# A change to a kernel

A Trainium2 kernel in Tile. Each change is traced through the code before it is run; then its result is given, and at the end why.

## The inputs

From the reference program:

~~~python
D_MODEL = 1024
BATCH = 1
SEQ = 256
DEPTH = 2
D_FF = 2816
NSA_HEADS = 8
NSA_GROUPS = 2
NSA_HPG = NSA_HEADS // NSA_GROUPS
NSA_DH = 64
CMP_BLOCK = 32
CMP_STRIDE = 16
CMP_HIDDEN = 256
SEL_BLOCK = 64
SEL_TOPN = 16
WINDOW = 512
Q_BLOCK = 64
GLA_HEADS = 4
GLA_DK = 128
GLA_DV = 256
GLA_RANK = 16
GLA_TAU = 16.0
GLA_CHUNK = 64
REL_BUCKETS = 32
REL_MAX_DIST = 1024
EPS = 1e-6
NEG = -1e30
W_IN_SPLITS = (
    NSA_HEADS * NSA_DH,
    6 * NSA_GROUPS * NSA_DH,
    3 * NSA_HEADS,
    GLA_HEADS * GLA_DK,
    GLA_HEADS * GLA_DK,
    GLA_HEADS * GLA_DV,
    GLA_RANK,
    GLA_HEADS * GLA_DV,
    2 * D_MODEL,
)
D_IN = sum(W_IN_SPLITS)
kernel_name = "hybrid_nsa_gla_macaron_t5bias"
_drawn_inputs = setup_inputs
def setup_inputs(seed: int = 0) -> dict:
    key = jax.random.key(seed)
    ks = jax.random.split(key, 32)
    f32 = jnp.float32
    L, D = DEPTH, D_MODEL
    def w(k, shape, fan_in):
        return jax.random.normal(k, shape, f32) * fan_in ** -0.5
    def gain(k, shape):
        return 1.0 + 0.05 * jax.random.normal(k, shape, f32)
    return {
        "x": jax.random.normal(ks[0], (BATCH, SEQ, D), f32),
        "rel_table": 0.2 * jax.random.normal(ks[1], (REL_BUCKETS, NSA_HEADS), f32),
        "ffn1_norm": gain(ks[2], (L, D)),
        "ffn1_w_gate": w(ks[3], (L, D, D_FF), D),
        "ffn1_w_up": w(ks[4], (L, D, D_FF), D),
        "ffn1_w_down": w(ks[5], (L, D_FF, D), D_FF),
        "mix_norm": gain(ks[6], (L, D)),
        "w_in": w(ks[7], (L, D, D_IN), D),
        "cmp_pos_k": 0.5 * jax.random.normal(ks[8], (L, CMP_BLOCK, NSA_DH), f32),
        "cmp_pos_v": 0.5 * jax.random.normal(ks[9], (L, CMP_BLOCK, NSA_DH), f32),
        "cmp_k_w1": w(ks[10], (L, CMP_BLOCK * NSA_DH, CMP_HIDDEN), CMP_BLOCK * NSA_DH),
        "cmp_k_w2": w(ks[11], (L, CMP_HIDDEN, NSA_DH), CMP_HIDDEN),
        "cmp_v_w1": w(ks[12], (L, CMP_BLOCK * NSA_DH, CMP_HIDDEN), CMP_BLOCK * NSA_DH),
        "cmp_v_w2": w(ks[13], (L, CMP_HIDDEN, NSA_DH), CMP_HIDDEN),
        "gla_a_w2": w(ks[14], (L, GLA_RANK, GLA_HEADS * GLA_DK), GLA_RANK),
        "gla_a_b": 0.1 * jax.random.normal(ks[15], (L, GLA_HEADS * GLA_DK), f32),
        "gla_out_norm": gain(ks[16], (L, GLA_HEADS * GLA_DV)),
        "w_branch_nsa": w(ks[17], (L, NSA_HEADS * NSA_DH, D), NSA_HEADS * NSA_DH),
        "w_branch_gla": w(ks[18], (L, GLA_HEADS * GLA_DV, D), GLA_HEADS * GLA_DV),
        "w_out": w(ks[19], (L, D, D), D),
        "ffn2_norm": gain(ks[20], (L, D)),
        "ffn2_w_gate": w(ks[21], (L, D, D_FF), D),
        "ffn2_w_up": w(ks[22], (L, D, D_FF), D),
        "ffn2_w_down": w(ks[23], (L, D_FF, D), D_FF),
        "final_norm": gain(ks[24], (D,)),
    }
def setup_inputs(seed=0):
    import zlib
    import numpy as np
    out = dict(_drawn_inputs(seed))
    spreads = {}
    factors = {'cmp_pos_k': 4.106, 'gla_a_b': 2.979}
    for name, (base, spread) in spreads.items():
        noise = np.random.default_rng([zlib.crc32(name.encode()), seed]).standard_normal(out[name].shape)
        drawn = base * np.exp(spread * noise) if base else spread * noise
        out[name] = __import__('jax').numpy.asarray(drawn.astype(out[name].dtype))
    for name, factor in factors.items():
        out[name] = (out[name] * factor).astype(out[name].dtype)
    return out
~~~

## The kernel

This version passes the check below. Parts that the changes do not touch are left out, as marked.

~~~python
import numpy as np
import concourse.bass as bass
import concourse.tile as tile
from concourse import mybir
F32 = mybir.dt.float32
F32R = mybir.dt.float32r
I32 = mybir.dt.int32
AF = mybir.ActivationFunctionType
OP = mybir.AluOpType
AX = mybir.AxisListType
PSUM = bass.MemoryType.PSUM
DRAM = bass.MemoryType.DRAM
P = 128
D = 1024
T = 256
L = 2
FF = 2816
NK = D // P
NFF = FF // P
H = 8
G = 2
DH = 64
NC = 15
HG = 4
DK = 128
DV = 256
EPS = 1e-6
NEG = -1e30
N_RAW = 3
N_SPLIT = 3
LEAD = 2
SLOW = 1
class Weights:
    def __init__(self, nc, pools, chunks):
        self.nc, self.pools, self.chunks = nc, pools, chunks
        self.raw, self.split = {}, {}
        self.n_load = self.n_take = 0
        self.at = (0, 0)
        self.n_prep = (-1, 1)
        self.cast_done = []
    def load(self, n):
        while self.n_load < min(n, len(self.chunks)):
            ap, rows, cols = self.chunks[self.n_load]
            t = self.pools["raw"].tile([P, 2048], F32, name=f"raw{self.n_load}", tag="raw")
# ... lines 45 to 53 left out
    def cast(self):
        c, part = self.at
        if c >= len(self.chunks):
            return
        self.load(c + 1)
        _, rows, cols = self.chunks[c]
        if part == 0:
            self.split[c] = tuple(
                self.pools["w"].tile([P, 2048], F32R, name=f"w{x}{c}", tag=f"w{x}") for x in "hl"
            )
        wh, wl = self.split[c]
        cut = (rows + 1) // 2 * cols
        s = slice(0, cut) if part == 0 else slice(cut, rows * cols)
        self.nc.scalar.activation(wh[:, s], self.raw[c][:, s], AF.Copy)
        self.cast_done.append((c, part, s))
        self.at = (c, 1) if part == 0 else (c + 1, 0)
    def prep(self):
        self.cast()
        if not self.cast_done:
            return
        c, part, s = self.cast_done.pop(0)
        wh, wl = self.split[c]
        self.nc.vector.tensor_sub(wl[:, s], self.raw[c][:, s], wh[:, s].bitcast(F32))
        self.n_prep = (c, part)
        if part == 1:
            del self.raw[c]
            self.load(c + 1 + N_RAW)
    def take(self):
        c = self.n_take
        self.n_take += 1
        while self.n_prep < (c, 1):
            self.prep()
        _, rows, cols = self.chunks[c]
        wh, wl = self.split.pop(c)
        return tuple(x[:, : rows * cols].rearrange("p (r c) -> p r c", c=cols) for x in (wh, wl))
class Trunk:
    def __init__(self, tc, a, out):
        self.tc, self.nc, self.a, self.out = tc, tc.nc, a, out
        self.pct = {}
    def bank(self, name, tag="sd"):
        return self.ps[tag].tile([P, 512], F32, name=name, tag=tag)
    def t4(self, name, dt=F32):
        return self.pt4.tile([P, 1024], dt, name=name, tag="t4")
    def t2(self, name, dt=F32):
        return self.pt2.tile([P, 512], dt, name=name, tag="t2")
    def small(self, shape, name, bufs=2):
        return self.psm.tile(shape, F32, name=f"{name}_{self.uid()}", tag=name, bufs=bufs)
    def mm3(self, out, lh, ll, rh, rl, first, last):
        mm = self.nc.tensor.matmul
        mm(out, lh, rh, start=first, stop=False, skip_group_check=True)
        mm(out, lh, rl, start=False, stop=False, skip_group_check=True)
        mm(out, ll, rh, start=False, stop=last, skip_group_check=True)
    def mm2(self, b, lh, ll, x, first, last):
        mm = self.nc.tensor.matmul
        mm(b, lh, x[2], start=first, stop=False, skip_group_check=True)
        mm(b[:, 0:T], ll, x[0], start=False, stop=last, skip_group_check=True)
    def halves(self, o, b):
        self.nc.scalar.activation(o, b[:, T : 2 * T], AF.Copy)
        self.nc.vector.tensor_add(o, b[:, 0:T], o)
    def splits(self, name, n):
        out = []
        for i in range(0, n, 2):
            t = self.t4(f"{name}{i}_{self.uid()}", F32R)
            out += [(t[:, o : o + T], t[:, o + T : o + 2 * T], t[:, o : o + 2 * T]) for o in (0, 512)]
        return out
    def mm(self, out, l, r, first=True, last=True):
        self.nc.tensor.matmul(out, l, r, start=first, stop=last, skip_group_check=True)
    def post_x(self, j, gain):
        self.split_x(j, gain)
        self.square(j)
    def split_x(self, j, gain):
        nc = self.nc
        x = self.x[j]
        nc.scalar.activation(self.xh[j], x, AF.Copy, scale=gain)
        nc.vector.scalar_tensor_tensor(
            self.xl[j], x, gain, self.xh[j].bitcast(F32), op0=OP.mult, op1=OP.subtract
        )
    def square(self, j):
        sq = self.psq.tile([P, T], F32, name=f"sq{self.uid()}", tag="sq" if j else "acc")
        self.nc.scalar.activation(sq, self.x[j], AF.Square)
        if j == 0:
            self.acc = sq
        else:
            self.nc.vector.tensor_add(self.acc, self.acc, sq)
    def uid(self):
        self._uid = getattr(self, "_uid", 0) + 1
        return self._uid
    def stat(self):
        self.st = self.bank(f"st{self.uid()}")
        for tt in range(2):
            self.mm(self.st[:, tt : tt + 1], self.acc[:, tt * P : tt * P + P], self.ones, tt == 0, tt == 1)
    def rstd_col(self):
        nc = self.nc
        ms = self.small([P, 2], "ms")
        nc.vector.tensor_scalar(ms, self.st[:, 0:2], 1.0 / D, EPS, op0=OP.mult, op1=OP.add)
        self.rs = self.small([P, 2], "rs")
        nc.gpsimd.tensor_tensor(self.rs, ms, self.mhalf[:, 0:2], op=OP.pow)
    def rstd_row(self):
        nc = self.nc
        b = self.bank(f"rb{self.uid()}")
        for tt in range(2):
            self.mm(b[:, tt * P : tt * P + P], self.rs[:, tt : tt + 1].to_broadcast([P, P]), self.ident)
        self.rbc = self.prb.tile([P, T], F32, name=f"rbc{self.uid()}", tag="rbc")
        nc.vector.tensor_copy(self.rbc, b[:, 0:T])
    def pair(self, ps, n0, n1, wh, wl, ks=range(NK)):
        for n in range(n0, n1):
            for k in ks:
                r = n * NK + k
                self.mm3(ps[:, n * T : n * T + T], wh[:, r], wl[:, r], self.xh[k], self.xl[k],
                         n == 0 and k == 0, k == NK - 1)
    def lead_pair(self, ps, wh, wl, stat=True):
        for k in range(NK - 1):
            for n in range(2):
                r = n * NK + k
                self.mm3(ps[:, n * T : n * T + T], wh[:, r], wl[:, r], self.xh[k], self.xl[k],
                         n == 0 and k == 0, False)
        k = NK - 1
        for n in range(2):
            r = n * NK + k
            self.mm3(ps[:, n * T : n * T + T], wh[:, r], wl[:, r], self.xh[k], self.xl[k], False, True)
        if stat:
            self.stat()
            self.rstd_col()
    def final_x(self, j):
        if j == 0:
            self.fin = [[self.bank(f"fin{t}{e}") for e in range(2)] for t in range(2)]
        xg = self.xg.pop(j)
        for tt in range(2):
            self.nc.tensor.transpose(self.fin[tt][j // 4][:, j % 4 * P : j % 4 * P + P], xg[:, tt * P : tt * P + P], self.ident)
    def ffn(self, l, f, next_gain, hook=None):
        nc, W = self.nc, self.W
        start = l == 0 and f == 0
        hs = []
        lows = []
        def gate(i, b):
            u = self.t2(f"u{self.uid()}")
            g = u[:, 0:T]
            self.halves(g, b)
            nc.vector.tensor_mul(g, g, self.rbc)
            nc.scalar.activation(g, g, AF.Silu)
            return u
        def gate2(u):
            nc.vector.tensor_mul(u[:, 0:T], u[:, 0:T], self.rbc)
        def up(i, u, b):
            if i % 2 == 0:
                hs.extend(self.splits("h", 2))
            h = u[:, T : 2 * T]
            self.halves(h, b)
            nc.vector.tensor_mul(h, u[:, 0:T], h)
            nc.scalar.activation(hs[i][0], h, AF.Copy)
            lows.append((hs[i][1], h, hs[i][0].bitcast(F32)))
        def low():
            nc.vector.tensor_sub(*lows.pop(0))
        wait = None
        for i in range(NFF):
            wh, wl = W.take()
            bs = [self.bank(f"ff{self.uid()}") for _ in range(2)]
            if i == 0:
                for k in range(NK):
                    for n in range(2):
                        r = n * NK + k
                        self.mm2(bs[n], wh[:, r], wl[:, r], self.xx[k], k == 0, k == NK - 1)
                if not start:
                    self.stat()
                    self.rstd_col()
                    W.prep()
                W.prep()
                wait = bs
                continue
            for k in range(NK):
                self.mm2(bs[0], wh[:, k], wl[:, k], self.xx[k], k == 0, k == NK - 1)
            if i == 1:
                if start:
                    self.stat()
                    self.rstd_col()
                    self.constants()
                else:
                    self.rstd_row()
                    u0 = gate(0, wait[0])
                    gate2(u0)
                    up(0, u0, wait[1])
            if not (i == 1 and start):
                u = gate(i, bs[0])
            W.prep()
            if not (i == 1 and start):
                gate2(u)
            for k in range(NK):
                self.mm2(bs[1], wh[:, NK + k], wl[:, NK + k], self.xx[k], k == 0, k == NK - 1)
            if i == 1 and start:
                self.rstd_row()
                u0 = gate(0, wait[0])
                W.prep()
                gate2(u0)
                up(0, u0, wait[1])
                u = gate(i, bs[0])
                W.prep()
                gate2(u)
                up(i, u, bs[1])
            else:
                up(i, u, bs[1])
                W.prep()
                if start and i == 0:
                    W.prep()
            low()
            if hook:
                hook(i)
        while lows:
            low()
        for j in range(NK):
            b = self.bank(f"dn{self.uid()}", "mm")
            for half in range(2):
                wh, wl = W.take()
                for r in range(11):
                    k = half * 11 + r
                    self.mmx(j, b, wh[:, r], wl[:, r], hs[k], k == 0, k == NFF - 1)
                if half == 0 or j < NK - 1:
                    W.prep()
                    W.prep()
                if next_gain is None and half == 0 and j > 0:
                    self.final_x(j - 1)
            self.add_half(j, b)
            if next_gain is None:
                self.square(j)
                xg = self.t2(f"xg{j}")[:, 0:T]
                nc.vector.tensor_scalar(xg, self.x[j], self.final[:, j : j + 1], None, op0=OP.mult)
                self.xg[j] = xg
            else:
                self.post_x(j, next_gain[:, j : j + 1])
        W.prep()
        W.prep()
    def mmx(self, j, b, lh, ll, x, first, last):
        if j < NK - 1:
            self.mm2(b, lh, ll, x, first, last)
        else:
            self.mm3(b[:, 0:T], lh, ll, x[0], x[1], first, last)
    def add_half(self, j, b):
        for s in (slice(0, T), slice(T, 2 * T))[: 2 if j < NK - 1 else 1]:
            self.nc.vector.scalar_tensor_tensor(self.x[j], b[:, s], 0.5, self.x[j], op0=OP.mult, op1=OP.add)
    def mixer(self, l, next_gain):
        nc, W = self.nc, self.W
        gens = []
        def slot():
            self.n_slot = getattr(self, "n_slot", 0) + 1
            for g in list(gens):
                try:
                    next(g)
                except StopIteration:
                    gens.remove(g)
        def T_pair(evac):
            wh, wl = W.take()
            ps = self.bank(f"mm{self.uid()}", "mm")
            for n in range(2):
                self.pair(ps, n, n + 1, wh, wl, range(0, 4))
                slot()
                self.pair(ps, n, n + 1, wh, wl, range(4, 8))
                if n == 1:
                    evac(ps)
                W.prep()
                slot()
        def scaled(out, ps, c=None):
            i0 = ps.rearrange("p (n t) -> p n t", n=2)
            r = self.rbc.unsqueeze(1).broadcast_to([P, 2, T])
            if c is None:
                nc.vector.tensor_tensor(out, i0, r, op=OP.mult)
            else:
                nc.vector.scalar_tensor_tensor(out, i0, c, r, op0=OP.mult, op1=OP.mult)
        wh, wl = W.take()
        ps = self.bank(f"mm{self.uid()}", "mm")
        self.lead_pair(ps, wh, wl)
        for x in range(3, 8):
            self.load_w1(l, x // 4, x % 4)
        W.prep()
        W.prep()
        kvs = self.t4(f"kvs{l}")
        kk = kvs[:, 0:512].rearrange("p (b t) -> p b t", b=2)
        vs = kvs[:, 512:1024].rearrange("p (t n) -> p t n", t=2)
        q = self.t4(f"q{l}").rearrange("p (i t) -> p i t", i=4)
        alr = self.small([P, 2, 16], "alr", 1)
        gth = self.small([P, 2, 24], "gth", 1)
        gat = self.small([P, 2, 4, 2, 2], "gat", 1)
        gcmp = self.small([P, 2, 8], "gcmp", 1)
        vb_ps = [self.bank(f"vg{self.uid()}") for _ in range(2)]
        for half in range(2):
            wh, wl = W.take()
            for tt in range(2):
                for r in range(4):
                    k = half * 4 + r
                    s = slice(tt * P, tt * P + P)
                    self.mm3(vb_ps[tt][:, 0:296], self.xh[k][:, s], self.xl[k][:, s], wh[:, r], wl[:, r],
                             k == 0, k == NK - 1)
            if half == 0:
                self.rstd_row()
                kc = self.t2(f"kc{l}")
                scaled(kc.rearrange("p (n t) -> p n t", n=2), ps)
                def cmp():
                    yield from self.compress(l, kc)
                    while not q_done:
                        yield
                    self.pct[l] = yield from self.cmp_probs(l, q, gcmp)
                q_done = []
                gens.append(cmp())
                rs2 = self.small([P, 2], "rs2")
                nc.vector.tensor_scalar(rs2, self.rs, 0.5, None, op0=OP.mult)
            W.prep()
            W.prep()
            slot()
        for tt in range(2):
            rc = self.rs[:, tt : tt + 1]
            b = vb_ps[tt]
            nc.vector.tensor_scalar(vs[:, tt], b[:, 0:256], rc, None, op0=OP.mult)
            nc.vector.tensor_scalar(alr[:, tt], b[:, 280:296], rc, None, op0=OP.mult)
            nc.scalar.activation(gth[:, tt], b[:, 256:280], AF.Tanh, scale=rs2[:, tt : tt + 1])
        for tt in range(2):
            g4 = gth[:, tt].rearrange("p (g i b) -> p b i g", g=2, i=4)
            for b in range(2):
                nc.vector.tensor_scalar(gat[:, b, :, :, 1 - tt], g4[:, b + 1], 1.0, None, op0=OP.add)
            nc.vector.tensor_scalar(
                gcmp[:, 1 - tt], gth[:, tt].rearrange("p (h b) -> p b h", b=3)[:, 0], 1.0, None, op0=OP.add
            )
        gla = {}
        qs = [self.t4(f"qs{g}{l}", F32R).rearrange("p (i t) -> p i t", i=4) for g in range(2)]
        kh = self.t4(f"kh{l}", F32R).rearrange("p (g b t) -> p g b t", g=2, b=2)
        kl = self.t4(f"kl{l}", F32R).rearrange("p (g b t) -> p g b t", g=2, b=2)
        hi = [slice(0, 64), slice(64, 128)]
        def k_evac(ps):
            scaled(kk, ps)
            nc.gpsimd.memset(kl.rearrange("p g b t -> p (g b t)").bitcast(F32), 0.0)
            for g in range(2):
                for r in (hi[g], hi[1 - g]):
                    nc.scalar.activation(kh[r, g], kk[hi[g]], AF.Copy)
            def later():
                yield
                for g in range(2):
                    nc.vector.tensor_sub(kl[hi[g], g], kk[hi[g]], kh[hi[g], g].bitcast(F32))
            gens.append(later())
        def q_evac(i):
            def go(ps):
                o = q[:, i : i + 2]
                scaled(o, ps, DH ** -0.5)
                for g in range(2):
                    nc.scalar.activation(qs[g][hi[g], i : i + 2], o[hi[g]], AF.Copy)
                def later():
                    yield
                    for g in range(2):
                        nc.vector.tensor_sub(qs[g][hi[1 - g], i : i + 2], o[hi[g]], qs[g][hi[g], i : i + 2].bitcast(F32))
                gens.append(later())
            return go
        T_pair(k_evac)
        T_pair(q_evac(0))
# ... lines 403 to 410 left out
        def side():
            yield
            yield
            yield
            yield from self.attend(l, q, qs, kh, kl, vs, gat, gcmp)
            yield from self.gla_gates(l, alr, gla)
            yield from self.gla_mid(l, qr, kr, gla)
            print("att,gates,mid", self.n_slot)
            yield from self.gla_out(l, qr, vb, rr, gla)
            print("out", self.n_slot)
# ... lines 421 to 426 left out
        for h in range(HG):
            wh, wl = W.take()
            b = self.bank(f"mm{self.uid()}", "mm")
            for tt in range(2):
                for k in range(NK):
                    s = slice(tt * P, tt * P + P)
                    self.mm3(b[:, tt * DV : tt * DV + DV], self.xh[k][:, s], self.xl[k][:, s], wh[:, k], wl[:, k],
                             k == 0 and tt == 0, k == NK - 1)
                    if k == 3:
                        slot()
                W.prep()
                if tt == 1:
                    for t2 in range(2):
                        nc.scalar.activation(vb[t2][:, h * DV : h * DV + DV], b[:, t2 * DV : t2 * DV + DV], AF.Copy,
                                             scale=self.rs[:, t2 : t2 + 1])
                slot()
        def r_evac(i):
            def go(ps):
                o = rr[i // 2][:, i % 2 * 2 : i % 2 * 2 + 2]
                scaled(o, ps)
                th = self.t2(f"rt{self.uid()}").rearrange("p (n t) -> p n t", n=2)
                nc.scalar.activation(th, o, AF.Tanh, scale=0.5)
                def later():
                    yield
                    nc.vector.scalar_tensor_tensor(o, th, 1.0, o, op0=OP.add, op1=OP.mult)
                gens.append(later())
            return go
        for i in range(4):
            T_pair(r_evac(i))
# ... lines 456 to 459 left out
            def gm_evac(ps, i=i):
                o = gm[i // 2][:, i % 2 * 2 : i % 2 * 2 + 2]
                scaled(o, ps)
                nc.scalar.activation(o, o, AF.Tanh, scale=0.5)
# ... lines 464 to 468 left out
        def merge_evac(j, b):
            if j % 2 == 0:
                y.extend(self.splits("y", 2))
            u = self.t2(f"ym{self.uid()}")
            for n in range(2):
                s = slice(n * T, n * T + T)
                nc.vector.scalar_tensor_tensor(u[:, s], gm[2 * n + j // 4][:, j % 4], 1.0, b[:, s], op0=OP.add, op1=OP.mult)
            nc.vector.tensor_add(u[:, 0:T], u[:, 0:T], u[:, T : 2 * T])
            nc.scalar.activation(y[j][0], u[:, 0:T], AF.Copy)
            return y[j][1], u[:, 0:T], y[j][0].bitcast(F32)
        for j in range(NK):
            wh, wl = W.take()
# ... lines 481 to 485 left out
            if j < NK - 1:
                W.prep()
            nc.vector.tensor_sub(*low)
            W.prep()
            if j == NK - 1:
                W.prep()
        for i in range(4):
            wh, wl = W.take()
            for n in range(2):
# ... lines 495 to 499 left out
                if j < NK - 1:
                    W.prep()
                self.post_x(j, next_gain[:, j : j + 1])
        W.prep()
    def load_w1(self, l, kv, i):
        t = self.t4(f"w1_{l}{kv}{i}")
        self.nc.gpsimd.dma_start(t, self.a["w1"][l, kv, :, i * 1024 : i * 1024 + 1024])
        self.w1[l, kv, i] = t.rearrange("p (j n) -> p j n", n=256)
    def compress(self, l, kc):
# ... lines 509 to 511 left out
        for v in range(2):
            for g in range(2):
                rows = slice(64 * g, 64 * g + 64)
                nc.scalar.activation(kt[0:64, v, g, :], kc[rows, v * T : v * T + T], AF.Copy)
                nc.scalar.activation(kt[64:128, v, g, 0 : T - 1], kc[rows, v * T + 1 : v * T + T], AF.Copy)
            yield
        for v in range(2):
# ... lines 519 to 540 left out
        h4 = self.t2(f"h4{l}")
        nc.scalar.activation(h4, hb, AF.Copy)
        yield
        yield
# ... lines 545 to 563 left out
        for g in range(2):
            for e in range(2):
                self.mm(vbk[0:NC, 64 * g : 64 * g + 64], sl[:, 2 + e, g * NC : g * NC + NC], self.w2[:, l, 1, e, :],
                        e == 0 and g == 0, e == 1)
        self.kcm = self.small([P, 2 * NC], "kcm", 1)
        vcm = self.small([16, P], "vcm", 1)
        nc.vector.memset(self.kcm, 0.0)
        for g in range(2):
            rows = slice(64 * g, 64 * g + 64)
            nc.scalar.activation(self.kcm[rows, g * NC : g * NC + NC], kb[rows, 0:NC], AF.Copy, scale=0.5)
        nc.scalar.activation(vcm[0:NC, :], vbk[0:NC, 0:P], AF.Copy, scale=0.5)
        yield
        yield
        rp = self.bank(f"rp{l}")
        self.mm(rp[0:120, 0:P], self.rep[0:NC, :], vcm[0:NC, :])
        self.vblk = self.psm.tile([P, 512], F32, name=f"vblk{l}", tag="vblk", bufs=1)
# ... lines 580 to 585 left out
    def gla_gates(self, l, alr, out):
# ... lines 587 to 590 left out
        at = self.at3
        for r in (0, 64):
            nc.scalar.activation(at[r : r + 16], tp[0:16, 0:T], AF.Copy)
        nc.vector.tensor_sub(at[32:48], tp[0:16, 0:T], at[0:16].bitcast(F32))
        yield
        yield
        yield
        A, B = self.t4(f"ga{l}"), self.t4(f"gb{l}")
        for i in range(2):
            zb = self.bank(f"z{i}{l}")
            for n in range(2):
                h = 2 * i + n
                self.mm(zb[:, n * T : n * T + T], self.aw3[:, l, h * DK : h * DK + DK], at, n == 0)
            for n in range(2):
                h = 2 * i + n
# ... lines 606 to 614 left out
        C, E = self.t4(f"gc{l}"), self.t4(f"ge{l}")
# ... lines 616 to 631 left out
    def gla_mid(self, l, qr, kr, g):
# ... lines 633 to 649 left out
        for tt in range(2):
            tb = self.bank(f"tb{tt}{l}")
            for h in range(HG):
                s = slice(h * T + tt * P, h * T + tt * P + P)
                nc.tensor.transpose(tb[:, h * P : h * P + P], g["ebl"][:, s], self.ident)
            nc.scalar.activation(kst[:, tt * 512 : tt * 512 + 512], tb, AF.Copy)
            yield
        yield
        g["kst"] = kst
    def gla_out(self, l, qd, vb, rr, g):
# ... lines 660 to 662 left out
        def state(h):
            S = self.t4(f"S{h}{l}")
# ... lines 665 to 675 left out
        def outs(h):
            S = states.pop(h)
# ... lines 678 to 696 left out
            for tt in range(2):
                s = slice(tt * DV, tt * DV + DV)
                nc.scalar.activation(on[:, s], ob[:, s], AF.Copy, scale=rs[:, tt : tt + 1])
            return on
        def back(h, on):
            tb = self.bank(f"ot{h}{l}")
# ... lines 703 to 715 left out
            t4 = t.rearrange("p (n x t) -> p n x t", n=2, x=2)
            nc.scalar.activation(t4[:, :, 0], u, AF.Copy, scale=0.5)
            return t4[:, :, 1], u, t4[:, :, 0].bitcast(F32)
        def low(o, u, oh):
            nc.vector.scalar_tensor_tensor(o, u, 0.5, oh, op0=OP.mult, op1=OP.subtract)
        def head(h):
            state(h)
            yield
            yield
            on = yield from outs(h)
            yield
            yield
            lo = back(h, on)
            yield
            low(*lo)
        heads, n = [], 0
        while heads or n < 4 * HG:
            if n % 4 == 0 and n < 4 * HG:
                heads.append(head(n // 4))
            n += 1
# ... lines 736 to 741 left out
    def attend(self, l, q, qs, kh, kl, vs, gat, gcmp):
        nc = self.nc
        nxt = {}
        def scores(i, b):
            def biased(L, mx, g, x, src):
                h = 4 * g + i
                s, bias = ((slice(0, 256), self.bias[:, h, :]), (slice(256, 384), self.bias[:, h, P:T]))[x]
                nc.vector.tensor_tensor_reduce(L[:, s], src, bias, scale=1.0, scalar=-3e38, op0=OP.add, op1=OP.max,
                                               accum_out=mx[:, 2 * g + x : 2 * g + x + 1])
            S = []
# ... lines 752 to 763 left out
            if b == 0:
                for g in range(2):
                    o = S0[:, g * T : g * T + T].rearrange("p (b s) -> p b s", b=2)
                    for n, k in enumerate((kh, kl)):
                        self.mm(o, qs[g][:, i, 0:P], k[:, g, :, 0:P], g == 0 and n == 0, n == 1)
                for y in range(2):
                    L, m = (Ls, mx) if y == 0 else nxt[1]
# ... lines 771 to 773 left out
            nc.vector.tensor_scalar(nm, mx, -1.0, None, op0=OP.mult)
            return Ls, nm
        def exps(Ls, nm):
            sm = self.small([P, 4], "sm", 3)
            for g in range(2):
                for x, s in enumerate((slice(0, 256), slice(256, 384))):
                    n = slice(2 * g + x, 2 * g + x + 1)
                    nc.scalar.activation(Ls[g][:, s], Ls[g][:, s], AF.Exp, bias=nm[:, n], accum_out=sm[:, n])
            return sm
        def scale(i, b, Ls, sm):
            rc = self.small([P, 4], "rc", 3)
            nc.vector.reciprocal(rc, sm)
            nc.vector.scalar_tensor_tensor(rc, rc, 0.5, gat[:, b, i].rearrange("p g t -> p (g t)"), op0=OP.mult, op1=OP.mult)
            for g in range(2):
                nc.vector.tensor_scalar(Ls[g][:, 0:256], Ls[g][:, 0:256], rc[:, 2 * g : 2 * g + 1], None, op0=OP.mult)
                nc.vector.tensor_scalar(Ls[g][:, 256:384], Ls[g][:, 256:384], rc[:, 2 * g + 1 : 2 * g + 2], None, op0=OP.mult)
        def turn(Ls):
            pts = []
            for g in range(2):
                tb = self.bank(f"pt{self.uid()}")
                nc.tensor.transpose(tb[:, 0:P], Ls[g][:, 256:384], self.ident)
                nc.tensor.transpose(tb[:, P:T], Ls[g][:, 0:P], self.ident)
                nc.tensor.transpose(tb[:, T : T + P], Ls[g][:, P:T], self.ident)
                pt = self.t2(f"PT{self.uid()}")
                nc.scalar.activation(pt[:, 0:384], tb[:, 0:384], AF.Copy)
                pts.append(pt)
            return pts
        def values(i, b, pts, O):
            for g in range(2):
                o = O[64 * g : 64 * g + 64]
                v = slice(b * P + 64 * g, b * P + 64 * g + 64)
                self.mm(o[:, 0:T], vs[:, 0, v], pts[g][:, 0:T], b == 0, False)
                self.mm(o[:, P:T], vs[:, 1, v], pts[g][:, T : T + P], False, False)
        units = [(i, b) for i in range(4) for b in range(2)]
        live = {}
        O = None
        last = None
        for n in range(len(units) + 2):
            if n >= 2:
                i, b = units[n - 2]
                if b == 0:
                    O = self.bank(f"O{i}{l}")
                values(i, b, live[n - 2]["pts"], O)
                if b == 1:
# ... lines 818 to 820 left out
                    self.mm(O[:, 0:T], self.vblk[0:120, i * P : i * P + P], pct[0:120, :], False, True)
                    nc.scalar.activation(self.oa[i][0], O[:, 0:T], AF.Copy)
                    last = (self.oa[i][1], O[:, 0:T], self.oa[i][0].bitcast(F32))
                del live[n - 2]
# ... lines 825 to 843 left out
    def cmp_probs(self, l, q, gcmp):
# ... lines 845 to 849 left out
        for x, tt in enumerate((1, 0)):
            for i in range(4):
                n = (x * 4 + i) * 2 * NC
                self.mm(sb[:, n : n + 2 * NC], q[:, i, tt * P : tt * P + P], self.kcm, x == 0 and i == 0)
            if x == 0:
                yield
# ... lines 856 to 875 left out
        yield
        yield
        tb = self.bank(f"ct{l}")
        for x, tt in ((1, 0), (0, 1)):
            nc.tensor.transpose(tb[0:120, tt * P : tt * P + P], pc[:, x].rearrange("p h c -> p (h c)"), self.ident)
        pct = self.small([P, T], "pct", 1)
        nc.scalar.activation(pct[0:120, :], tb[0:120, 0:T], AF.Copy)
        yield
        return pct
    def go(self):
        from contextlib import ExitStack
        nc, tc, a = self.nc, self.tc, self.a
        with ExitStack() as st:
            pool = lambda n, b, **k: st.enter_context(tc.tile_pool(name=n, bufs=b, **k))
            cp = pool("const", 1)
            self.psm = pool("small", 2)
            self.psq = pool("sq", 1)
            self.prb = pool("rb", 2)
            self.pt4 = pool("t4", 15)
            self.pt2 = pool("t2", 9)
            pools = dict(raw=pool("raw", N_RAW), w=pool("w", N_SPLIT))
            self.ps = dict(mm=pool("psm", 2, space=PSUM), sd=pool("pss", 6, space=PSUM))
            dr = pool("dram", 1, space=DRAM)
            st.enter_context(tc.manual_schedule())
            chunks = []
            for l in range(L):
                def ffn_chunks(f):
                    for i in range(NFF):
                        chunks.append((a["gu"][l, f, i], 16, P))
                    for i in range(16):
                        chunks.append((a["wd"][l, f, i], 11, P))
                ffn_chunks(0)
                wt = [(a["wt"][l, i], 16, P) for i in range(20)]
                vg = [(a["vg"][l, i], 4, 296) for i in range(2)]
                vbc = [(a["vb"][l, i], 8, 256) for i in range(4)]
                chunks += wt[:1] + vg + wt[1:8] + vbc + wt[8:]
                chunks += [(a["wb"][l, i], 12, P) for i in range(8)]
                chunks += [(a["wo"][l, i], 16, P) for i in range(4)]
                ffn_chunks(1)
            self.W = W = Weights(nc, pools, chunks)
            self.xs = cp.tile([P, NK, T], F32, name="xs")
            self.x = [self.xs[:, j, :] for j in range(NK)]
            xs = [cp.tile([P, 2 * T], F32R, name=f"xs{j}") for j in range(NK)]
            self.xx = [(t[:, 0:T], t[:, T : 2 * T], t) for t in xs]
            self.xh, self.xl = [x[0] for x in self.xx], [x[1] for x in self.xx]
            self.xg = {}
            self.w1 = {}
            sm = cp.tile([P, 80], F32, name="sm")
            nc.scalar.dma_start(sm, a["sm"])
            first = pools["raw"].tile([P, 2048], F32, name="raw0", tag="raw")
            view = lambda t, p: t.rearrange("p (n k c) -> p n k c", n=2, k=NK)[:, :, 2 * p : 2 * p + 2, :]
            for p in range(4):
                nc.sync.dma_start(self.xs[:, 2 * p : 2 * p + 2, :], a["x"][:, 2 * p : 2 * p + 2, :])
                nc.sync.dma_start(view(first, p), view(a["gu"][0, 0, 0], p))
            W.n_load = 1
            warm = self.small([P, 2], "warm", 1)
            nc.vector.memset(warm, 0.0)
            nc.scalar.activation(warm, warm, AF.Silu)
            idle = self.t2("idle")
            nc.vector.memset(idle, 0.0)
            wb = self.bank("wb")
            for _ in range(2):
                self.mm(wb, idle[:, 0:P], idle)
            gain = lambda l, n: sm[:, (l * 3 + n) * 8 : (l * 3 + n) * 8 + 8]
            self.final = sm[:, 48:56]
            self.gon = sm[:, 56:72]
            self.gab = sm[:, 72:80]
            cst = cp.tile([P, 672], F32, name="cst")
            W.load(2)
            nc.sync.dma_start(cst[:, 0:128], a["cst"][:, 0:128])
            W.load(N_RAW)
            self.ident = cst[:, 0:128]
            self.smask = cst[:, 128:384]
            self.sel = cst[:, 384:416]
            self.rep = cst[:, 416:536]
            self.bdm = cst[:, 536:544]
            self.flip = cst[:, 544:672]
            self.brev = []
            self.ones = cp.tile([P, 1], F32, name="ones")
            self.mhalf = cp.tile([P, 8], F32, name="mhalf")
            nc.vector.memset(self.ones, 1.0)
            nc.vector.memset(self.mhalf, -0.5)
            w0 = W.split[0] = tuple(pools["w"].tile([P, 2048], F32R, name=f"w{x}0", tag=f"w{x}") for x in "hl")
            for p in range(4):
                for j in (2 * p, 2 * p + 1):
                    self.split_x(j, gain(0, 0)[:, j : j + 1])
                nc.scalar.activation(view(w0[0], p), view(first, p), AF.Copy)
                nc.vector.tensor_sub(view(w0[1], p), view(first, p), view(w0[0], p).bitcast(F32))
            w1 = W.split[1] = tuple(pools["w"].tile([P, 2048], F32R, name=f"w{x}1", tag=f"w{x}") for x in "hl")
            for s in (slice(0, 512), slice(512, 1024)):
                nc.scalar.activation(w1[0][:, s], W.raw[1][:, s], AF.Copy)
                nc.vector.tensor_sub(w1[1][:, s], W.raw[1][:, s], w1[0][:, s].bitcast(F32))
            W.at, W.n_prep = (1, 1), (1, 0)
            W.load(1 + N_RAW)
            sq = [self.t4(f"sq{x}") for x in range(2)]
            for x in range(2):
                xx = self.xs[:, 4 * x : 4 * x + 4, :]
                nc.gpsimd.tensor_mul(sq[x].rearrange("p (j t) -> p j t", j=4), xx, xx)
            def constants():
                nc.gpsimd.dma_start(cst[:, 128:672], a["cst"][:, 128:672])
                self.cmask = cp.tile([P, P], I32, name="cmask")
                nc.gpsimd.dma_start(self.cmask, a["cmask"])
                self.pos = cp.tile([P, L, 2, 16], F32, name="pos")
                nc.gpsimd.dma_start(self.pos, a["pos"])
                self.w2 = cp.tile([P, L, 2, 2, 64], F32, name="w2")
                nc.gpsimd.dma_start(self.w2, a["w2"])
                self.aw3 = cp.tile([80, L, 512], F32R, name="aw3")
                self.at3 = cp.tile([80, T], F32R, name="at3")
                nc.gpsimd.memset(self.at3.bitcast(F32), 0.0)
                awr = self.t4("awr")
                nc.gpsimd.memset(awr[0:80], 0.0)
                for r in (0, 32, 64):
                    nc.gpsimd.dma_start(awr[r : r + 16].rearrange("p (l n) -> p l n", l=L), a["aw2"])
                self.awr = awr
                rel = self.rel = cp.tile([33, 8], F32, name="rel")
                nc.gpsimd.dma_start(rel, a["rel"])
                hot = self.hot = self.t2("hot")
                nc.gpsimd.dma_start(hot[0:33, 0:383], a["hot"])
                self.bias = cp.tile([P, H, T], F32, name="bias")
                self.att = [cp.tile([P, 512], F32, name=f"att{i}") for i in range(2)]
                for t in self.att:
                    nc.gpsimd.memset(t, 0.0)
            self.constants = constants
            W.cast()
            nc.vector.tensor_add(sq[0], sq[0], sq[1])
            nc.vector.tensor_add(sq[0][:, 0:512], sq[0][:, 0:512], sq[0][:, 512:1024])
            self.acc = self.psq.tile([P, T], F32, name="acc0", tag="acc")
            nc.vector.tensor_add(self.acc, sq[0][:, 0:256], sq[0][:, 256:512])
            W.prep()
            def bias_hook(i):
                if i == 5:
                    fb = self.bank("fb")
                    self.mm(fb[0:8, 0:383], self.rel, self.hot[0:33, 0:383])
                    aw3 = self.aw3.rearrange("p l n -> p (l n)")
                    nc.scalar.activation(aw3, self.awr[0:80], AF.Copy)
                    nc.vector.tensor_sub(aw3[64:80], self.awr[64:80], aw3[64:80].bitcast(F32))
                    fs = self.t2("fs")
                    nc.scalar.activation(fs[0:8, 0:383], fb[0:8, 0:383], AF.Copy)
                    fd = dr.tile([8, 383], F32, name="fd")
                    nc.gpsimd.dma_start(fd, fs[0:8, 0:383])
                    f = fd[:]
                    for x in range(2):
                        t = self.t4(f"brev{x}")
                        nc.gpsimd.dma_start(t.rearrange("p (h s) -> p h s", h=4), bass.AP(
                            tensor=f.tensor, offset=f.offset + 383 * 4 * x, ap=[[1, P], [383, 4], [1, T]]))
                        self.brev.append(t)
                if i in (10, 12, 14, 16):
                    x, y = divmod((i - 10) // 2, 2)
                    b = self.bank(f"bf{x}{y}")
                    self.mm(b, self.flip, self.brev[x][:, 512 * y : 512 * y + 512])
                    nc.scalar.activation(
                        self.bias[:, 4 * x + 2 * y : 4 * x + 2 * y + 2, :].rearrange("p h s -> p (h s)"), b, AF.Copy)
            for l in range(L):
                def hook(i, l=l):
                    if l == 0:
                        bias_hook(i)
                    if i == NFF - 1:
                        for x in range(3):
                            self.load_w1(l, 0, x)
                self.ffn(l, 0, gain(l, 1), hook)
                self.mixer(l, gain(l, 2))
                self.ffn(l, 1, gain(l + 1, 0) if l + 1 < L else None)
            self.stat()
            self.rstd_col()
            self.final_x(NK - 1)
            for tt in range(2):
                for e in range(2):
                    o = self.t2(f"out{tt}{e}")
                    b = self.fin[tt][e]
                    if e == 0:
                        nc.scalar.activation(o, b, AF.Copy, scale=self.rs[:, tt : tt + 1])
                    else:
                        nc.vector.tensor_scalar(o, b, self.rs[:, tt : tt + 1], None, op0=OP.mult)
                    nc.sync.dma_start(self.out[tt, :, e * 512 : e * 512 + 512], o)
def _bucket(n):
    exact = 16
    nf = np.maximum(n, 1).astype(np.float32)
    r = np.log(nf / np.float32(exact)) / np.float32(np.log(1024 / exact)) * np.float32(32 - exact)
    return np.where(n < exact, n, np.minimum(exact + r.astype(np.int32), 31))
def _constants():
    cst = np.zeros((P, 672), np.float32)
    cst[:, 0:128] = np.eye(P)
    cst[:, 128:384] = np.arange(T) % 64 != 0
    cst[:, 544:672] = np.eye(P)[::-1]
    for r in range(P):
        cst[r, 384 + r % 32] = 1
    for h in range(H):
        for c in range(NC):
            cst[c, 416 + h * NC + c] = 1
            cst[h * NC + c, 536 + (h % 4) * 2 + h // 4] = 1
    j, i = np.arange(P)[:, None], np.arange(P)[None]
    cmask = ((j // 64 == i // 64) & (i >= j)).astype(np.int32)
    hot = np.zeros((33, 383), np.float32)
    d = 255 - np.arange(256)
    hot[_bucket(d), np.arange(256)] = 1
    hot[32, 256:] = NEG
    return cst, cmask, hot
def _layout(i):
    c = np.ascontiguousarray
    cst, cmask, hot = _constants()
    tiles = lambda w: w.reshape(w.shape[0] // P, P, -1)
    a = dict(cst=cst, cmask=cmask, hot=hot)
    a["x"] = c(np.asarray(i["x"])[0].T.reshape(NK, P, T).transpose(1, 0, 2))
    v = {k: np.asarray(x) for k, x in i.items()}
    pj = lambda g: g.reshape(-1, P).T
    a["sm"] = c(np.concatenate(
        [pj(v[n][l]) for l in range(L) for n in ("ffn1_norm", "mix_norm", "ffn2_norm")]
        + [pj(v["final_norm"])] + [pj(v["gla_out_norm"][l]) for l in range(L)]
        + [pj(v["gla_a_b"][l]) for l in range(L)], axis=1))
    a["pos"] = c(np.stack([v["cmp_pos_k"], v["cmp_pos_v"]], 1).reshape(L, 2, 16, 2, 64).transpose(3, 4, 0, 1, 2).reshape(P, L, 2, 16))
    a["w1"] = c(np.stack([v["cmp_k_w1"], v["cmp_v_w1"]], 1).reshape(L, 2, 16, P, 256).transpose(0, 1, 3, 2, 4).reshape(L, 2, P, 4096))
    a["w2"] = c(np.stack([v["cmp_k_w2"], v["cmp_v_w2"]], 1).reshape(L, 2, 2, P, 64).transpose(3, 0, 1, 2, 4))
    a["aw2"] = c(v["gla_a_w2"].transpose(1, 0, 2))
    a["rel"] = c(np.concatenate([v["rel_table"], np.ones((1, H), np.float32)], 0))
    gu, wd = [], []
    for l in range(L):
        for f in (1, 2):
            g = np.stack([v[f"ffn{f}_w_gate"][l], v[f"ffn{f}_w_up"][l]])
            gu.append(g.reshape(2, NK, P, NFF, P).transpose(3, 2, 0, 1, 4).reshape(NFF, P, 2048))
            w = v[f"ffn{f}_w_down"][l].reshape(2, 11, P, NK, P)
            wd.append(w.transpose(3, 0, 2, 1, 4).reshape(16, P, 11 * P))
    a["gu"] = c(np.stack(gu).reshape(L, 2, NFF, P, 2048))
    a["wd"] = c(np.stack(wd).reshape(L, 2, 16, P, 11 * P))
    wt, vg, vb, wb, wo = [], [], [], [], []
    perm = np.concatenate([np.concatenate([np.arange(64) + 64 * x, np.arange(64) + 64 * (4 + x)]) for x in range(4)])
    for l in range(L):
        w = v["w_in"][l]
        kv = lambda n: w[:, 512 + 128 * n : 640 + 128 * n]
        cols = np.concatenate(
            [kv(0), kv(1), kv(2), kv(4), w[:, perm], w[:, 1304:1816], w[:, 1816:2328], w[:, 3368:4392], w[:, 4392:6440]], 1)
        wt.append(cols.reshape(NK, P, 20, 2, P).transpose(2, 1, 3, 0, 4).reshape(20, P, 2048))
        n = np.concatenate([kv(3), kv(5), w[:, 1280:1304], w[:, 3352:3368]], 1)
        vg.append(n.reshape(2, 4, P, 296).transpose(0, 2, 1, 3).reshape(2, P, 4 * 296))
        vb.append(w[:, 2328:3352].reshape(NK, P, 4, 256).transpose(2, 1, 0, 3).reshape(4, P, 2048))
        b = np.concatenate([v["w_branch_nsa"][l][perm], v["w_branch_gla"][l]], 0)
        wb.append(b.reshape(12, P, NK, P).transpose(2, 1, 0, 3).reshape(NK, P, 12 * P))
        wo.append(v["w_out"][l].reshape(NK, P, 4, 2, P).transpose(2, 1, 3, 0, 4).reshape(4, P, 2048))
    for k, x in dict(wt=wt, vg=vg, vb=vb, wb=wb, wo=wo).items():
        a[k] = c(np.stack(x))
    return a
def kernel(**inputs):
    import concourse.bacc as _bacc
    from concourse.bass_utils import run_bass_kernel_spmd as _run
    arrays = _layout(inputs)
    nc = _bacc.Bacc("TRN2", target_bir_lowering=False, num_devices=1)
    aps = {k: nc.dram_tensor(f"in_{k}", x.shape, mybir.dt.from_np(x.dtype), kind="ExternalInput").ap() for k, x in arrays.items()}
    out = nc.dram_tensor("out", (2, P, D), F32, kind="ExternalOutput").ap()
    with tile.TileContext(nc) as tc:
        Trunk(tc, aps, out).go()
    r = _run(nc, [{f"in_{k}": x for k, x in arrays.items()}], core_ids=[0])
    o = r.results[0]["out"]
    return o.reshape(1, T, D)
~~~

## The check

Each version is built for the chip and then run in the instruction-level simulator with its race detector on. The run must end, and the outputs must be finite and agree with the reference within bounds. A version can fail by a data race, a semaphore race, a deadlock, NaN or inf, wrong values, a read of memory that it has not written, or a refusal by the build. The simulator fills memory that was never written with NaN and refuses most reads of bytes that still belong to an earlier tile. Tile gives a tile its slot at its first write; tiles of one tag take their slots in the order in which the code first writes them, while other ready work may be reordered; a deadlock over slots is found when the kernel is built.

## Change 1, to the kernel above

~~~diff
--- before.py
+++ after.py
@@ -252,8 +252,6 @@
             else:
                 up(i, u, bs[1])
                 W.prep()
-                if start and i == 0:
-                    W.prep()
             low()
             if hook:
                 hook(i)
@@ -1003,12 +1001,11 @@
             nc.vector.tensor_add(self.acc, sq[0][:, 0:256], sq[0][:, 256:512])
             W.prep()
             def bias_hook(i):
+                if i < 5:
+                    return
                 if i == 5:
                     fb = self.bank("fb")
                     self.mm(fb[0:8, 0:383], self.rel, self.hot[0:33, 0:383])
-                    aw3 = self.aw3.rearrange("p l n -> p (l n)")
-                    nc.scalar.activation(aw3, self.awr[0:80], AF.Copy)
-                    nc.vector.tensor_sub(aw3[64:80], self.awr[64:80], aw3[64:80].bitcast(F32))
                     fs = self.t2("fs")
                     nc.scalar.activation(fs[0:8, 0:383], fb[0:8, 0:383], AF.Copy)
                     fd = dr.tile([8, 383], F32, name="fd")
@@ -1019,6 +1016,11 @@
                         nc.gpsimd.dma_start(t.rearrange("p (h s) -> p h s", h=4), bass.AP(
                             tensor=f.tensor, offset=f.offset + 383 * 4 * x, ap=[[1, P], [383, 4], [1, T]]))
                         self.brev.append(t)
+                aw3 = self.aw3.rearrange("p l n -> p (l n)")
+                if i == 7:
+                    nc.scalar.activation(aw3, self.awr[0:80], AF.Copy)
+                if i == 8:
+                    nc.vector.tensor_sub(aw3[64:80], self.awr[64:80], aw3[64:80].bitcast(F32))
                 if i in (10, 12, 14, 16):
                     x, y = divmod((i - 10) // 2, 2)
                     b = self.bank(f"bf{x}{y}")
~~~

### Trace

1. The diff, hunk by hunk.
   - `ffn`: removes `if start and i == 0: W.prep()` from the final else branch. This concerns the raw and w tags and the counters `W.at` and `W.n_prep`.
   - `bias_hook`, top: adds `if i < 5: return`.
   - `bias_hook`, i == 5: removes the `aw3` view, the ScalarE copy `awr[0:80]` to `aw3`, and the VectorE subtract on `aw3[64:80]`.
   - `bias_hook`, after that block: builds the view for each i >= 5, copies at i == 7 and subtracts at i == 8. This touches the const tile `aw3` [80, 2, 512] and the t4 tile `awr` [128, 1024].

2. Does losing the `W.prep()` shift the weight pipeline? At i = 0 the loop runs `if i == 0: ... W.prep(); wait = bs; continue`, so the else branch is never reached with i = 0. At i = 1 with `start`, the if branch is taken. At i = 2 and at i = 21 the else branch runs with i nonzero, so the condition was false. The removed line never executed, and the sequence of casts, subtracts, loads and takes is identical.

3. Does the early return skip work? `hook(i)` is reached for i = 1 to 21. For i = 1 to 4 the old body matched neither `i == 5` nor the tuple (10, 12, 14, 16), so it did nothing. The return leaves only `bias_hook`; the caller's `if i == NFF - 1` still issues three `load_w1` calls at i = 21.

4. Is the name `aw3` bound whenever it is used? It is assigned on every call with i >= 5, outside the i == 5 block. Trips: i = 5 runs the fb block, which no longer names `aw3`; i = 6 only builds a view; i = 7 copies; i = 8 subtracts with a view built in the same call; i = 10 does the first flip matmul; i = 21 builds an unused view. `self.aw3` and `self.awr` come from `constants()`, called at i = 1. A view emits no instruction.

5. Are the bytes written before the reads? `awr[0:80]` is zeroed by the GpSimd memset, then rows 0-15, 32-47 and 64-79 are filled by three DMAs, all traced at i = 1. The copy reads 80 partitions by 1024 columns, all written, and writes all of `aw3`, also 80 x 1024. The subtract at i = 8 reads `awr[64:80]` and the copy's `aw3[64:80]`, then overwrites the latter in place. The pair now straddles two hooks, but nothing in trips 7 and 8 writes `aw3` between them. Tile tracks the ScalarE-to-VectorE dependence by tile access, so the distance does not remove the wait.

6. Are the operands legal? Shapes are [80, 1024] for the copy and [16, 1024] for the subtract. All are in SBUF, and both subtract inputs start at partition 64, the same quadrant. That avoids the hang the Trainium skill describes in "VectorE: DVE Perf Modes" for two SBUF inputs in different quadrants.

7. Can holding `awr` three trips longer exhaust the 15 t4 slots? First writes in order:
   - sq0, sq1 and awr are 1 to 3.
   - h for trips 0/1, 2/3 and 4/5 are 4 to 6: `up` at an even i makes a tile before its hook.
   - brev0 and brev1 at i = 5 are 7 and 8.
   - h for 6/7 up to 18/19 are 9 to 15.
   - h for 20/21 is 16, and the three w1 tiles are 17 to 19.

   The sixteenth needs one release: sq0 was last read for `acc`, before trip 0. Of 17 to 19, one can use sq1, one `awr` and one a brev tile. `awr` is last read at i = 8, and brev1 at i = 16, both before i = 21. No cycle arises: neither moved instruction allocates a t4 slot or waits for a tile created later.

8. Do the moved instructions disturb neighbours? At i = 5 ScalarE now goes to the `fs` copy, which waits for the `fb` matmul; its source and the fs-to-fd DMA chain are unchanged. At i = 7 the copy follows `up`'s ScalarE copy of h, and at i = 8 the subtract follows `low()`. Each depends only on earlier work. PSUM tags and t2 counts stay as they were, since neither instruction touches them.

9. Does any reader of `aw3` come before i = 8? The visible reader is `self.mm(zb..., self.aw3[:, l, ...], at, n == 0)` in `gla_gates`, called from `side()` in `mixer(0)`, after all 22 trips. It therefore sees high parts in rows 0-47 and low parts in rows 64-79, as before. Layer 1 does not call `bias_hook`, so the conversion occurs once. Omitted lines of `gla_gates` also run in the mixer, after trip 8.

10. Weighing. The riskiest new access is the i = 8 subtract reading `aw3[64:80]` a trip after its producer; the tracked dependence on the i = 7 copy closes it, and the mixer's later start covers the readers. The removed prep was dead code, and the longer `awr` lifetime ends before its slot is needed. The forecast is that the version passes with the same values.

Verdict before the run: it passes the check (chance of passing: 97 in 100).

### Result

The version passed the check.

## Why change 1 passed

A near version deadlocked:

~~~text
DeadlockException: Deadlock detected!
Tile wh51_2922 (needed by I-2924, InstActivation from kernel.py::67) is waiting for a slot of tag 'wh' of pool 'w' (bufs=3); all of that tag's slots are held by wh48_2555, wh49_2669, wh50_2809.
Tile raw54_3043 (needed by I-3044, InstDMACopy from kernel.py::51) is waiting for a slot of tag 'raw' of pool 'raw' (bufs=3); all of that tag's slots are held by raw51_2673, raw52_2813, raw53_2926.
If the tiles on a line above must be live at the same time, raise bufs= for their tag or give some of them another tag.
  line 1123, in kernel: with tile.TileContext(nc) as tc:
~~~

From that version to this one:

~~~diff
--- before.py
+++ after.py
@@ -253,6 +253,4 @@
                 up(i, u, bs[1])
                 W.prep()
-                if start and i == 4:
-                    W.prep()
             low()
             if hook:
@@ -1004,10 +1002,9 @@
             W.prep()
             def bias_hook(i):
+                if i < 5:
+                    return
                 if i == 5:
                     fb = self.bank("fb")
                     self.mm(fb[0:8, 0:383], self.rel, self.hot[0:33, 0:383])
-                    aw3 = self.aw3.rearrange("p l n -> p (l n)")
-                    nc.scalar.activation(aw3, self.awr[0:80], AF.Copy)
-                    nc.vector.tensor_sub(aw3[64:80], self.awr[64:80], aw3[64:80].bitcast(F32))
                     fs = self.t2("fs")
                     nc.scalar.activation(fs[0:8, 0:383], fb[0:8, 0:383], AF.Copy)
@@ -1020,4 +1017,9 @@
                             tensor=f.tensor, offset=f.offset + 383 * 4 * x, ap=[[1, P], [383, 4], [1, T]]))
                         self.brev.append(t)
+                aw3 = self.aw3.rearrange("p l n -> p (l n)")
+                if i == 7:
+                    nc.scalar.activation(aw3, self.awr[0:80], AF.Copy)
+                if i == 8:
+                    nc.vector.tensor_sub(aw3[64:80], self.awr[64:80], aw3[64:80].bitcast(F32))
                 if i in (10, 12, 14, 16):
                     x, y = divmod((i - 10) // 2, 2)
~~~

The weight cadence is the easiest thing to break. On every `start` trip, i = 0 hits `continue`, so the removed `if start and i == 0: W.prep()` never ran. Removing it leaves the order of casts unchanged.

That order keeps the first-half cast of chunk c+3 behind the last matmuls of chunk c. In the head loop, take 48 begins with `W.at` at (50, 1). The prep after `tt == 0` casts (50, 1), and only the prep after `tt == 1` casts (51, 0) into the slot of wh48.

The near version tests `i == 4`, which does run, so one extra half-cast persists from then on. The `tt == 0` prep then casts (51, 0) while the `tt == 1` matmuls of chunk 48 are still to come. The message shows exactly this: wh51 waits with wh48, wh49 and wh50 held, and raw54 waits behind raw51. Likely the `slot()` work puts TensorE instructions ahead of those matmuls that need ScalarE copies queued behind the blocked cast; the message names no such pair. The rule is the three-slot `w` pool, from code and message.

The moved `aw3` pair takes no `w`, `raw` or t4 slot, stays ordered by tracked accesses, and finishes before `gla_gates`.

The trace in hindsight. The forecast was right. Step 2 decided it: "The removed line never executed", which fixes the cast order. Step 7 then closed the longer life of `awr`: its last read is at i = 8, and the recount of 15 t4 slots, with w1 tiles as 17 to 19, holds. Steps 4 and 5 close the name and the bytes. Step 9 partly rested on left-out lines of `gla_gates`, and step 5 on Tile's access tracking. The pass settles the doubts about slots at the build and those about the moved pair in the simulator only; a chip run is not run.

To carry over. When a `W.prep()` is added or removed in a loop that casts ahead, check whether its condition can be met, then count whether the first-half cast of chunk c+3 still follows the last matmul of chunk c, especially where `slot()` work sits between.
